# A change to a kernel

A Trainium2 kernel in Tile. Each change is traced through the code before it is run; then its result is given, and at the end why.

## The inputs

From the reference program:

~~~python
D_MODEL = 1024
BATCH = 1
SEQ = 1024
DEPTH = 1
HEAD_DIM = 64
A_Q_HEADS = 8
A_KV_HEADS = 2
B_HEADS = 8
D_MIX = (A_Q_HEADS + B_HEADS) * HEAD_DIM
A_Q_W = A_Q_HEADS * HEAD_DIM
A_KV_W = A_KV_HEADS * HEAD_DIM
B_W = B_HEADS * HEAD_DIM
D_IN = A_Q_W + 2 * A_KV_W + 3 * B_W
WINDOW = 128
BLOCK = 128
ROT_DIMS = HEAD_DIM // 4
ROPE_THETA = 500000.0
GRID_W = 64
NA_ROWS_MAX = 8
NA_COLS = 16
N_EXPERTS = 32
TOP_K = 4
D_FF = 1024
SWIGLU_LIMIT = 7.0
SWIGLU_ALPHA = 1.702
MOE_BLOCK = 128
EPS = 1e-5
NEG = -1e30
kernel_name = "hybrid_swa_natten_moe_adaln"
_first_inputs = setup_inputs
_narrow_inputs = setup_inputs
_drawn_inputs = setup_inputs
def setup_inputs(seed: int = 0) -> dict:
    key = jax.random.key(seed)
    ks = jax.random.split(key, 20)
    f32 = jnp.float32
    nrm = lambda k, shape, sc: jax.random.normal(k, shape, f32) * sc
    return {
        "x": nrm(ks[0], (BATCH, SEQ, D_MODEL), 1.0),
        "c": nrm(ks[1], (BATCH, D_MODEL), 1.0),
        "w_ada": nrm(ks[2], (DEPTH, D_MODEL, 6 * D_MODEL), D_MODEL ** -0.5),
        "b_ada": nrm(ks[3], (DEPTH, 6 * D_MODEL), 0.02),
        "w_in": nrm(ks[4], (DEPTH, D_MODEL, D_IN), D_MODEL ** -0.5),
        "sink": nrm(ks[5], (DEPTH, A_Q_HEADS), 1.0),
        "rpb": nrm(ks[6], (DEPTH, B_HEADS, 2 * NA_ROWS_MAX - 1, 2 * NA_COLS - 1), 0.5),
        "g_out_a": 1.0 + nrm(ks[7], (DEPTH, A_Q_W), 0.02),
        "g_out_b": 1.0 + nrm(ks[8], (DEPTH, B_W), 0.02),
        "w_out": nrm(ks[9], (DEPTH, D_MIX, D_MODEL), D_MIX ** -0.5),
        "w_router": nrm(ks[10], (DEPTH, D_MODEL, N_EXPERTS), D_MODEL ** -0.5),
        "b_router": nrm(ks[11], (DEPTH, N_EXPERTS), 0.01),
        "w_gate_up": nrm(ks[12], (DEPTH, N_EXPERTS, D_MODEL, 2 * D_FF), D_MODEL ** -0.5),
        "b_gate_up": nrm(ks[13], (DEPTH, N_EXPERTS, 2 * D_FF), 0.01),
        "w_down": nrm(ks[14], (DEPTH, N_EXPERTS, D_FF, D_MODEL), D_FF ** -0.5),
        "b_down": nrm(ks[15], (DEPTH, N_EXPERTS, D_MODEL), 0.01),
        "g_final": 1.0 + nrm(ks[16], (D_MODEL,), 0.02),
    }
def setup_inputs(seed=0):
    import zlib
    import numpy as np
    out = dict(_first_inputs(seed))
    spreads = {}
    factors = {}
    for name, (base, spread) in spreads.items():
        noise = np.random.default_rng([zlib.crc32(name.encode()), seed]).standard_normal(out[name].shape)
        drawn = base * np.exp(spread * noise) if base else spread * noise
        out[name] = __import__('jax').numpy.asarray(drawn.astype(out[name].dtype))
    for name, factor in factors.items():
        out[name] = (out[name] * factor).astype(out[name].dtype)
    return out
def setup_inputs(seed=0):
    out = dict(_narrow_inputs(seed))
    wider = {'sink': 6.69,
     'g_out_a': 3.14,
     'g_out_b': 3.15,
     'b_gate_up': 12.0,
     'b_down': 12.0,
     'g_final': 3.26}
    for name, times in wider.items():
        mean = out[name].mean()
        out[name] = (mean + times * (out[name] - mean)).astype(out[name].dtype)
    return out
def setup_inputs(seed=0):
    import zlib
    import numpy as np
    out = dict(_drawn_inputs(seed))
    spreads = {}
    factors = {}
    for name, (base, spread) in spreads.items():
        noise = np.random.default_rng([zlib.crc32(name.encode()), seed]).standard_normal(out[name].shape)
        drawn = base * np.exp(spread * noise) if base else spread * noise
        out[name] = __import__('jax').numpy.asarray(drawn.astype(out[name].dtype))
    for name, factor in factors.items():
        out[name] = (out[name] * factor).astype(out[name].dtype)
    return out
~~~

## The kernel

This version passes the check below. Parts that the changes do not touch are left out, as marked.

~~~python
import numpy as np
import concourse.bass as bass
from concourse import mybir
F32 = mybir.dt.float32
F32R = mybir.dt.float32r
I32 = mybir.dt.int32
U32 = mybir.dt.uint32
AF = mybir.ActivationFunctionType
ALU = mybir.AluOpType
AX = mybir.AxisListType
PSUM = bass.MemoryType.PSUM
DRAM = bass.MemoryType.DRAM
D = 1024
S = 1024
NT = 8
KD = 8
E = 32
FF = 1024
EPS = 1e-5
NEG = -1e30
LIM = 7.0
ALPHA = 1.702
PITCH = 1152
ROWS = PITCH + S
MAXITEMS = 64
# ... lines 26 to 32 stand in the diff
STEPS_AHEAD = [1, 2, 1, 1, 1, 1, 1, 1]
BEGUN = sum(STEPS_AHEAD)
def visits():
    v = []
    for r, cap in enumerate(PLAN):
        off = 0
        while off < cap:
            end = min(cap, off + 512) if r or off else AHEAD
            blocks = []
            while off < end:
                n = min(128, end - off)
                blocks.append((off, n))
# ... lines 45 to 57 stand in the diff
    for st in "HL":
        q = []
        for n, v in enumerate(vis):
            if v[0] == st:
                q += [(n, "g", f, kh) for f in range(4) for kh in range(NP)]
                if st == "H":
                    q += [(n, "d", c, kh) for c in range(2) for kh in range(NP)]
                else:
                    q += [(n, "d", c, kh) for hh in range(2) for c in range(2)
                          for kh in range(NP // 2 * hh, NP // 2 * (hh + 1))]
        streams.append(q)
    hq, lq = streams
    out, hq = hq[:ALONE], hq[ALONE:]
    moved = lambda p: 1.45 + (0.3 * len(vis[p[0]][2]) if p[1] == "d" else 0)
    rate = sum(moved(p) for p in hq + lq) / sum(cost(p) for p in hq + lq)
    i, j, ahead = 0, 0, 0.0
    while i < len(hq) or j < len(lq):
        heavy = j >= len(lq) or (i < len(hq) and ahead >= 0)
        p = hq[i] if heavy else lq[j]
        i, j = i + heavy, j + (not heavy)
        out.append(p)
        ahead += moved(p) - cost(p) * rate
    return out
def constants():
    c = {}
    c["ident"] = np.eye(128, dtype=np.float32)
    pos = np.arange(S, dtype=np.float32)
    inv = (np.float32(500000.0) ** (-np.arange(0, 16, 2, dtype=np.float32) / np.float32(16.0))).astype(np.float32)
    ang = (pos[:, None] * inv[None, :]).astype(np.float32)
    cos, sin = np.cos(ang).astype(np.float32), np.sin(ang).astype(np.float32)
    rope = np.concatenate([cos, cos, -sin, sin], axis=1).astype(np.float32)
    c["rope"] = np.ascontiguousarray(rope.reshape(NT, 128, 32).transpose(1, 0, 2))
    qi = np.arange(128)[:, None]
    kj = np.arange(384)[None, :]
    c["mask_a"] = np.where(np.abs(kj - 128 - qi) <= 128, 0.0, NEG).astype(np.float32)
    col = np.arange(64)
    cs = np.clip(col - 8, 0, 48)
    ok = (col[None, :] >= cs[:, None]) & (col[None, :] < cs[:, None] + 16)
    mc = np.where(ok, 0.0, -NEG).astype(np.float32)
    c["mask_c"] = np.concatenate([mc, mc], axis=0)
    m9 = np.zeros((128, 9, 64), np.float32)
    m9[:64, 8] = -NEG
    m9[64:, 0] = -NEG
    c["mask_i"] = m9
    c["lower"] = (np.arange(128)[:, None] < np.arange(128)[None, :]).astype(np.float32)
    c["iota_e"] = np.tile(np.arange(32, dtype=np.float32), (128, 1))
    c["iota_p"] = np.arange(128, dtype=np.float32)[:, None].copy()
    caps = np.array(PLAN, np.float32)
    c["caps"] = np.tile(caps, (128, 1)).astype(np.float32)
    dummy = np.zeros((E * PITCH, 2), np.int32)
    dummy[:, 0] = np.arange(E * PITCH) % PITCH
    c["lst0"] = dummy
    return c
class Kernel:
    def __init__(self, tc, nc, args, dbg=None):
        self.tc, self.nc = tc, nc
        self.dbg = dbg or {}
        self.__dict__.update(args)
        self.scat = []
        self.added = [[], []]
    def mm3(self, ps, lh, ll, rh, rl, start, stop):
        mm = self.nc.tensor.matmul
        mm(ps, lh, rh, start=start, stop=False)
        mm(ps, ll, rh, start=False, stop=False)
        mm(ps, lh, rl, start=False, stop=stop)
    def split(self, hi, lo, src, eng_lo=None):
        nc = self.nc
        nc.scalar.activation(hi, src, AF.Copy)
        (eng_lo or nc.vector).tensor_tensor(lo, src, hi.bitcast(F32), op=ALU.subtract)
    def run(self):
        tc, nc = self.tc, self.nc
        with tc.tile_pool(name="dr", bufs=1, space=DRAM) as dr, tc.tile_pool(name="cp", bufs=1) as cp:
            self.d_q = dr.tile([1024, S], F32, name="d_q")
            self.d_k = [dr.tile([512, S], F32, name=f"d_k{n}") for n in range(2)]
            self.d_v = [dr.tile([S, 512], F32, name=f"d_v{n}") for n in range(2)]
            self.d_b = dr.tile([120, 64 * 128], F32, name="d_b")
            self.d_mod = dr.tile([1, 4096], F32, name="d_mod")
            self.d_x2 = dr.tile([S, D], F32, name="d_x2")
            self.d_h2 = dr.tile([ROWS, D], F32, name="d_h2")
            self.d_y = [dr.tile([ROWS, 512], F32, name=f"d_y{c}") for c in range(2)]
# ... lines 138 to 156 left out
            self.oh = op.tile([128, KD, S], F32R, name="oh")
            self.ol = op.tile([128, KD, S], F32R, name="ol")
# ... lines 159 to 168 left out
    def proj_and_a(self):
        tc, nc = self.tc, self.nc
        V, A, P, T = nc.vector, nc.scalar, nc.gpsimd, nc.tensor
        with (
            tc.tile_pool(name="hp", bufs=1) as hp,
            tc.tile_pool(name="kp", bufs=1) as kp,
            tc.tile_pool(name="ps", bufs=2, space=PSUM) as ps,
        ):
            self.ps = ps
            hh = hp.tile([128, KD, S], F32R, name="hh")
            hl = hp.tile([128, KD, S], F32R, name="hl")
# ... lines 180 to 185 left out
            kh = kp.tile([128, 2, S], F32R, name="kh")
# ... lines 187 to 189 left out
            self.kA = (kh, kl, vh, vl)
            kts = []
            def k_turn(i):
                kt = kts[i]
                pt = ps.tile([128, 512], F32, name="pt", bufs=1)
                for g in range(2):
                    T.transpose(pt[:, g * 128:(g + 1) * 128],
                                kt[:, 2 * g:2 * g + 2, :].rearrange("p u d -> p (u d)"), self.idt)
                sl = slice(i * 128, (i + 1) * 128)
                self.split(kh[:, :, sl], kl[:, :, sl], pt[:, 0:256].rearrange("p (g t) -> p g t", g=2))
            def keys_values(i):
# ... lines 201 to 206 left out
                self.split(vh[:, i, :], vl[:, i, :], p[:, 128:256])
# ... lines 208 to 211 left out
            with tc.tile_pool(name="xp", bufs=1) as xp:
# ... lines 213 to 217 left out
                for z in "0,1,w0,w1,2,w2,3,w3,4,w4,5,w5,w6,w7,6,7".split(","):
                    if z[0] == "w":
                        n = int(z[1:])
                        c, kk = divmod(n, 2)
                        w = wts[n] = xp.tile([128, 4, 512], F32, name="wa", bufs=2)
                        nc.sync.dma_start(w, self.w_ada[0, kk * 512:(kk + 1) * 512, c * 512:(c + 1) * 512]
# ... lines 224 to 237 left out
                xT = xp.tile([128, KD, S], F32, name="xT")
                for i in range(NT):
# ... lines 240 to 245 left out
                    for m in range(2):
                        pt = ps.tile([128, 512], F32, name="psc")
                        for k in range(4):
                            T.transpose(pt[:, k * 128:(k + 1) * 128], junk[:, (4 * m + k) * 128:(4 * m + k + 1) * 128],
                                        self.idt)
                        A.activation(xT[:, 4 * m:4 * m + 4, i * 128:(i + 1) * 128],
                                     pt.rearrange("p (k t) -> p k t", k=4), AF.Copy)
                pc = ps.tile([128, 512], F32, name="pm", bufs=3)
                for c in range(4):
                    acc = xp.tile([128, 512], F32, name="acc", bufs=2)
                    for k in range(KD):
# ... lines 257 to 269 left out
                for t0, t1 in ((0, 128), (128, 256), (256, 512), (512, 768), (768, 1024)):
                    for k in range(KD):
# ... lines 272 to 279 left out
            with tc.tile_pool(name="pp", bufs=1, reuse_waits="tile") as pp:
# ... lines 281 to 300 left out
                sm[0] = self.scores_a(units[0], q.pop(0))
                for u in range(len(units)):
# ... lines 303 to 306 left out
                    if u + 1 < len(units):
                        sm[u + 1] = self.scores_a(units[u + 1], q.pop(u + 1))
# ... lines 309 to 312 left out
                    self.out_a(units[u], sm.pop(u))
                for _ in fill:
                    pass
    def fillers(self, ccol):
# ... lines 317 to 332 left out
        for m, (d, c0, sc) in enumerate(todo):
# ... lines 334 to 336 left out
            for f in range(2):
                for t in range(2):
                    p = ps.tile([128, 512], F32, name="pm", bufs=3)
                    fs, ts = slice(f * 128, f * 128 + 128), slice(t * 512, t * 512 + 512)
                    for k in range(KD):
# ... lines 342 to 358 left out
    def halves(self, p, sc=1.0):
        n = p.shape[1]
        hi, lo = [self.pp.tile([128, 512], F32R, name="sth", tag="st", bufs=2)[:, :n] for _ in range(2)]
        self.nc.scalar.activation(hi, p, AF.Copy, scale=sc)
        self.nc.vector.scalar_tensor_tensor(lo, p, sc, hi.bitcast(F32), op0=ALU.mult, op1=ALU.subtract)
        return hi.bitcast(F32), lo.bitcast(F32)
    def w_chunk(self, c0):
# ... lines 366 to 368 left out
        lo = pool.tile([128, KD, 256], F32R, name="wlo", bufs=bufs)
        hi = pool.tile([128, KD, 256], F32R, name="whi", bufs=bufs)
        for kk in range(2):
            ks = slice(4 * kk, 4 * kk + 4)
            raw = self.kp.tile([128, 4, 256], F32, name="wraw", bufs=2)
            self.loaded = nc.sync.dma_start(raw, self.w_in[0, kk * 512:(kk + 1) * 512, c0:c0 + 256]
                                            .rearrange("(k p) n -> p k n", p=128)).ins
            self.split(hi[:, ks, :], lo[:, ks, :], raw, nc.gpsimd if kk else nc.vector)
        return hi, lo
    def t_form(self, p, i, wh, wl, cs):
        sl = slice(i * 128, (i + 1) * 128)
        for k in range(KD):
            self.mm3(p, self.hh[:, k, sl], self.hl[:, k, sl], wh[:, k, cs], wl[:, k, cs], k == 0, k == KD - 1)
# ... lines 382 to 399 left out
    def q_turn(self, qs):
        nc, pp, ps = self.nc, self.pp, self.ps
        pt = ps.tile([128, 512], F32, name="pt", bufs=1)
        for m in range(2):
            nc.tensor.transpose(pt[:, m * 128:(m + 1) * 128], qs[:, 2 * m:2 * m + 2, :].rearrange("p u d -> p (u d)"),
                                self.idt)
        ptv = pt[:, 0:256].rearrange("p (m t) -> p m t", m=2)
# ... lines 407 to 412 left out
    def scores_a(self, unit, q):
        g, i = unit
        nc, pp, ps = self.nc, self.pp, self.ps
        V, A, T = nc.vector, nc.scalar, nc.tensor
        kh, kl, vh, vl = self.kA
# ... lines 418 to 425 left out
        for j in range(4):
            p = ps.tile([128, 512], F32, name="psc")
            qj = q[:, j // 2, j % 2, :]
            T.matmul(p[:, :w], qj, kh[:, g, ks], start=True, stop=False)
# ... lines 430 to 442 left out
    def out_a(self, unit, s):
        g, i = unit
        nc, pp, ps = self.nc, self.pp, self.ps
        A, T = nc.scalar, nc.tensor
        kh, kl, vh, vl = self.kA
# ... lines 448 to 452 left out
        def turn(n):
            pt = ps.tile([128, 512], F32, name="ptp", bufs=1)
            for j in range(4):
                T.transpose(pt[:, j * 128:(j + 1) * 128], s[:, j, n * 128:(n + 1) * 128], self.idt)
            th = pp.tile([128, 512], F32R, name="th", bufs=2)
            tl = pp.tile([128, 512], F32R, name="tl", bufs=2)
            self.split(th, tl, pt)
# ... lines 460 to 472 left out
    def ada_rest(self, ccol):
        nc, pp, ps = self.nc, self.pp, self.ps
        V = nc.vector
        for n in range(8):
            c0 = 2048 + 512 * n
            acc = pp.tile([128, 512], F32, name="aacc", bufs=1)
            for k in range(KD):
# ... lines 480 to 536 left out
    def attention_b(self, op):
        tc, nc = self.tc, self.nc
        V, A, P, T = nc.vector, nc.scalar, nc.gpsimd, nc.tensor
        with (
            tc.tile_pool(name="bp", bufs=2, reuse_waits="tile") as bp,
            tc.tile_pool(name="pb", bufs=2, space=PSUM, reuse_waits="tile") as pb,
        ):
# ... lines 544 to 557 left out
            def keys(h):
                kh = bp.tile([128, S], F32R, name="kBh")
                kl = bp.tile([128, S], F32R, name="kBl")
                for t, d in zip((kh, kl), self.d_k):
# ... lines 562 to 565 left out
                heads.setdefault(h, {}).update(q=q, kh=kh, kl=kl)
# ... lines 567 to 580 left out
            pt = pb.tile([128, 512], F32, name="ptb")
            T.transpose(pt[:, 0:8], gt, self.idt[:8, :8])
            V.tensor_copy(self.gc, pt[:, 0:8])
# ... lines 584 to 618 left out
            for u in range(-3, N):
# ... lines 620 to 623 left out
                while due and (u >= due[0][0] or u == N - 1):
                    _, k, i0 = due.pop(0)
                    self.pair_b(k, i0, o2[k], rx)
    def pair_b(self, k, i0, o, rx):
        nc = self.nc
        pt = self.pb.tile([128, 512], F32, name="ptb")
        for j in range(4):
            nc.tensor.transpose(pt[:, 128 * j:128 * j + 128], rx[i0 + j].rearrange("p u d -> p (u d)"), self.idt)
        ts = slice(128 * i0, 128 * i0 + 512)
        nc.vector.tensor_tensor(o[:, ts], o[:, ts], pt, op=ALU.mult)
# ... lines 634 to 637 left out
    def scores_b(self, h, i, hd):
        nc, bp, pb = self.nc, self.bp, self.pb
        V, A, T = nc.vector, nc.scalar, nc.tensor
        te = hd["te"]
        if i < 2:
            k0, w, b = 0, 512, te[:, 6 - 2 * i:14 - 2 * i, :]
        elif i < 6:
            k0, w, b = 128 * (i - 2), 576, hd["ti"]
        else:
            s0 = 2 if i == 6 else 0
            k0, w, b = 512, 512, te[:, s0:s0 + 8, :]
        bias = b.rearrange("p r c -> p (r c)")
        q, kh, kl = hd["q"], hd["kh"], hd["kl"]
# ... lines 651 to 653 left out
        for m in range(2):
            ks = slice(k0 + m * hw, k0 + m * hw + hw)
            T.matmul(p[:, m, :hw], q[:, ts], kh[:, ks], start=True, stop=False)
# ... lines 657 to 662 left out
        return dict(k0=k0, w=w, s=s, sm=sm)
# ... lines 664 to 667 left out
    def turn_b(self, x, rb):
        T, bp, pb = self.nc.tensor, self.bp, self.pb
        s = x["s"]
        pt = pb.tile([128, 512], F32, name="ptb")
        th = bp.tile([128, 5, 128], F32R, name="thB")
        tl = bp.tile([128, 5, 128], F32R, name="tlB")
        for n in range(4):
            T.transpose(pt[:, n * 128:(n + 1) * 128], s[:, n * 128:(n + 1) * 128], self.idt)
# ... lines 676 to 678 left out
        self.split(th[:, 0:4, :], tl[:, 0:4, :], pt.rearrange("p (n t) -> p n t", n=4))
        if x["w"] > 512:
            self.split(th[:64, 4, :], tl[:64, 4, :], o[:64, 128:256])
        x.update(o=o, th=th, tl=tl)
        self.nc.vector.reciprocal(rb, x["sm"][:, 2:3])
    def out_b(self, h, i, x, vh, vl, o2):
        nc = self.nc
        A = nc.scalar
        k0, w, o, th, tl = x["k0"], x["w"], x["o"], x["th"], x["tl"]
# ... lines 688 to 690 left out
        for n in range(nk):
            r = 64 if n == 4 else 128
            t0 = k0 // 128 + n
# ... lines 694 to 696 left out
    def out_proj(self):
        tc, nc = self.tc, self.nc
        V, A, P, T = nc.vector, nc.scalar, nc.gpsimd, nc.tensor
        idt, ones = self.idt, self.ones
        wp = tc.alloc_tile_pool(name="wo", bufs=1, reuse_waits="tile")
        wo = []
        for k in range(KD):
            raw = self.wor[k] if k < len(self.wor) else self.w_out_rows(k)
            hi = wp.tile([128, D], F32R, name=f"woh{k}")
            lo = wp.tile([128, D], F32R, name=f"wol{k}")
            self.split(hi, lo, raw, P if k % 3 == 2 else V)
            wo.append((hi, lo))
        self.ap.release()
        self.ep = tc.alloc_tile_pool(name="ep", bufs=1, side="right", reuse_waits="tile")
        with (
            tc.tile_pool(name="qp", bufs=1, side="right", reuse_waits="tile") as qp,
            tc.tile_pool(name="pq", bufs=1, space=PSUM, reuse_waits="tile") as pq,
        ):
# ... lines 715 to 720 left out
            wr = qp.tile([128, KD, 32], F32, name="wr")
# ... lines 722 to 739 left out
            ps2 = pq.tile([128, 512], F32, name="pt", bufs=1)
# ... lines 741 to 782 left out
        V, A, P = nc.vector, nc.scalar, nc.gpsimd
# ... lines 784 to 794 left out
        (V if m else P).tensor_tensor(xt, xt, ya, op=ALU.add)
# ... lines 796 to 798 left out
        V, A = nc.vector, nc.scalar
# ... lines 800 to 809 left out
    def turn_h(self, x, **_):
        nc, ya = self.nc, x["ya"]
        x["ht"] = self.qp.tile([128, KD, 128], F32, name="ht", bufs=1)
        for m in range(2):
            pt = self.pq.tile([128, 512], F32, name="pt", bufs=1)
            for k in range(4):
                nc.tensor.transpose(pt[:, k * 128:(k + 1) * 128], ya[:, (4 * m + k) * 128:(4 * m + k + 1) * 128],
                                    self.idt)
            nc.scalar.activation(x["ht"][:, 4 * m:4 * m + 4, :], pt.rearrange("p (k t) -> p k t", k=4), AF.Copy)
    def logits(self, x, wr, br, **_):
        nc = self.nc
        pr = x["pr"] = self.pq.tile([128, 512], F32, name="pr", bufs=3)
        for k in range(KD):
# ... lines 823 to 825 left out
    def top(self, x, ie, **_):
        nc, qp, pr, i = self.nc, self.qp, x["pr"], x["i"]
        V, A, P, T = nc.vector, nc.scalar, nc.gpsimd, nc.tensor
# ... lines 829 to 849 left out
    def places(self, x, macc, gd, lo32, ie, ip, **_):
        nc, qp, pr, w, oh, mk, i = self.nc, self.qp, x["pr"], x["w"], x["oh"], x["mk"], x["i"]
        V, P, T = nc.vector, nc.gpsimd, nc.tensor
# ... lines 853 to 855 left out
        V.tensor_tensor(macc, macc, mk, op=ALU.add)
# ... lines 857 to 892 left out
    def lead(self, macc, ie, oh, e):
        nc, ep = self.nc, self.ep
        V, T, P = nc.vector, nc.tensor, nc.gpsimd
# ... lines 896 to 911 left out
        raw = ep.tile([128, 4, 512], F32, name="wr0")
        self.weights(raw, reg, "g", 0, 0)
# ... lines 914 to 924 left out
        self.led = dict(reg=reg, raw=raw, ls=ls, xg=xg, bt=self.bias_rows(reg))
# ... lines 926 to 929 left out
    def weights(self, t, e, kind, c, kh):
        nc = self.nc
        rows = slice(128 * KP * kh, 128 * KP * kh + 512)
# ... lines 933 to 940 left out
    def rank(self, qp, pq, macc, ie, ip, cap, oh, e):
        nc = self.nc
        V, A, P, T = nc.vector, nc.scalar, nc.gpsimd, nc.tensor
# ... lines 944 to 957 left out
        V.tensor_scalar(w[:32, 3, :], ie[:32], col[:, 2:3], None, op0=ALU.is_equal)
        V.tensor_copy(col[:, 3:4], pc[:32, 32:33])
        T.matmul(pc[:, 64:96], ip[:32].to_broadcast([32, 128]), w[:32, 3, :], start=True, stop=True)
        V.tensor_copy(self.ord_i, pc[0:1, 64:96])
        T.matmul(pc[:, 96:128], col[:, 3:4].to_broadcast([32, 128]), w[:32, 3, :], start=True, stop=True)
        order, cnt = w[:, 4, :], w[:, 5, :]
        V.tensor_copy(w[:, 4:6, :], pc[:, 64:128].rearrange("p (a e) -> p a e", a=2))
        if "ord" in self.dbg:
            nc.sync.dma_start(self.dbg["ord"], w[:, 4:6, :])
        V.tensor_tensor(w[:, 6, :], cnt, cap, op=ALU.subtract)
        th = qp.tile([128, 8], F32, name="thr")
        V.tensor_scalar(th, ie[:, 0:8], 128.0, None, op0=ALU.mult)
        g8 = qp.tile([128, 32, 8], F32, name="g8")
        V.tensor_tensor(g8, w[:, 6, :, None].to_broadcast([128, 32, 8]), th[:, None, :].to_broadcast([128, 32, 8]),
                        op=ALU.is_gt)
        nb = w[:, 7, :]
        V.tensor_reduce(nb, g8, axis=AX.X, op=ALU.add)
        V.tensor_reduce(th[:, 0:1], nb, axis=AX.X, op=ALU.add)
        V.tensor_copy(self.n_i, th[0:1, 0:1])
        T.transpose(pc[:32, 128:256], nb, self.idt)
        nbt = qp.tile([32, 128], F32, name="nbt")
        V.tensor_copy(nbt, pc[:32, 128:256])
        tri = qp.tile([32, 32], F32, name="tri")
        V.tensor_scalar(tri, ie[:32], ip[:32], None, op0=ALU.is_gt)
        T.matmul(pc[:, 256:288], nbt, tri, start=True, stop=True)
        st = w[:, 8, :]
        V.tensor_copy(st, pc[:, 256:288])
        V.tensor_tensor(w[:, 9, :], st, nb, op=ALU.add)
        V.tensor_scalar(w[:, 9, :], w[:, 9, :], ip, None, op0=ALU.is_gt)
        V.tensor_scalar(w[:, 10, :], st, ip, None, op0=ALU.is_le)
        V.tensor_tensor(w[:, 9, :], w[:, 9, :], w[:, 10, :], op=ALU.mult)
        it = qp.tile([128, 2], F32, name="itf")
        V.tensor_tensor(w[:, 10, :], w[:, 9, :], order, op=ALU.mult)
        V.tensor_reduce(it[:, 0:1], w[:, 10, :], axis=AX.X, op=ALU.add)
        V.tensor_scalar(w[:, 11, :], st, ip, None, op0=ALU.subtract)
        V.scalar_tensor_tensor(w[:, 11, :], w[:, 11, :], -128.0, cap, op0=ALU.mult, op1=ALU.add)
        V.tensor_tensor(w[:, 11, :], w[:, 11, :], w[:, 9, :], op=ALU.mult)
        V.tensor_reduce(it[:, 1:2], w[:, 11, :], axis=AX.X, op=ALU.add)
        V.tensor_copy(self.iti, it)
    def experts(self):
        tc, nc = self.tc, self.nc
        V, A, P, T = nc.vector, nc.scalar, nc.gpsimd, nc.tensor
        RAW, HOT, LOOK = 4, 6, 5
        vis = visits()
        seq = merged(vis)
        M = len(seq)
        nxt, prev = {}, {}
        for st in "HL":
            mine = [n for n, v in enumerate(vis) if v[0] == st]
            for x, y in zip(mine, mine[1:]):
                nxt[x], prev[y] = y, x
        regs, raw, cooked, lists, blk, biases, late = {}, {}, {}, {}, {}, {}, []
        xs, hs, accs = {}, {}, {}
        self.pe_time = 0.0
        led = self.led
        regs[0] = led["reg"]
        assert seq[0] == (0, "g", 0, 0)
        lv = self.d_l.rearrange("(e s) t -> e s t", e=E)
        wp = tc.alloc_tile_pool(name="wp", bufs=1, reuse_waits="tile")
        ph = tc.alloc_tile_pool(name="ph", bufs=1, space=PSUM, side="right", reuse_waits="tile")
        no_mates = lambda: [([], []), ([], [])]
        pos = {p: m for m, p in enumerate(seq)}
        self.held = [[-4, self.ep, 0], [-3, wp, 1], [-2, None, 2], [-1, None, 3]]
        def reg(n):
            if n not in regs:
                r = vis[n][1]
                regs[n] = nc.sync.value_load(self.ord_i[0:1, r:r + 1], min_val=0, max_val=E - 1)
            return regs[n]
        def load(m):
            n, kind, c, kh = seq[m]
            if kh % (NP // 2):
                return
            held = self.held if m >= ALONE else self.held[:2]
            slot = min(held, key=lambda x: x[0])
            slot[0] = pos[n, kind, c, kh + NP // 2 - 1]
            if m == 0:
                t = led["raw"]
            else:
                t = (slot[1] or lp).tile([128, 4, 512], F32, name="wr%d" % slot[2])
                self.weights(t, reg(n), kind, c, kh)
# ... lines 1038 to 1043 stand in the diff
            A.activation(hi, w, AF.Copy)
            for eng, cs in ((V, slice(0, 352)), (P, slice(352, 512))):
                eng.tensor_tensor(lo[:, :, cs], w[:, :, cs], hi[:, :, cs].bitcast(F32), op=ALU.subtract)
            cooked[m] = (hi, lo)
        def get_lists(n):
            st, r, blocks = vis[n]
            e = reg(n)
# ... lines 1051 to 1057 stand in the diff
        def get_bias(n):
            st = vis[n][0]
            if span(vis[n]):
                bt = led["bt"] if n == 0 else self.bias_rows(reg(n))
                pt = scratch(n == 0)
                T.transpose(pt[:, 0:16], bt, self.idt[:16, :16])
                bias = wp.tile([128, 16], F32, name="biasC", bufs=2)
                V.tensor_copy(bias[:, 0:8], pt[:, 0:8])
                V.tensor_scalar(bias[:, 8:16], pt[:, 8:16], 1.0, None, op0=ALU.add)
                biases[n] = bias
                return
            bias = lp.tile([128, 2048], F32, name="bias" + st)
            nc.sync.dma_start(bias[0:1, :], self.b_gate_up[0][bass.ds(reg(n), 1), :])
            P.partition_broadcast(bias, bias[0:1, :])
            biases[n] = bias
        def get_rows(n, j):
            st, r, blocks = vis[n]
            off, nt = blocks[j]
            ls = lists[n][j]
            xg = self.ep.tile([128, D], F32, name="xg", bufs=2)
            P.indirect_dma_start(out=xg[:nt], out_offset=None, in_=self.d_h2,
                                 in_offset=bass.IndirectOffsetOnAxis(ap=ls[:nt, 0:1], axis=0))
            blk.setdefault(n, []).append(dict(n=n, j=j, nt=nt, ls=ls, xg=xg))
        def scratch(early=False):
            if early:
                return ph.tile([128, 512], F32, name="accH", bufs=4)
            return pw.tile([128, 512], F32, name="pt", bufs=2)
        def turn(src, dst, nt, k0, early=False):
            n = src.shape[1] // 128
            hi, lo = dst
            step = 512 // nt
            for m in range(0, n, step):
                c = min(step, n - m)
                pt = scratch(early)
# ... lines 1092 to 1099 stand in the diff
                t = wp.tile([128, 8192], F32R, name=name + st)
            else:
# ... lines 1102 to 1107 stand in the diff
                            w[:, 1, :, o - blocks[0][0]:o - blocks[0][0] + nt]) for o, nt in blocks]
            full = sum(b[1] > 64 for b in blocks) * 128
            w = t[:, 0:2 * KD * full].rearrange("p (u k t) -> p u k t", u=2, k=KD) if full else None
            for o, nt in blocks:
                if nt > 64:
                    out.append((None, w[:, 0, :, at:at + nt], w[:, 1, :, at:at + nt]))
                    at += 128
                else:
                    q = t[:, 2 * KD * full:2 * KD * full + 2 * KD * nt].rearrange("p (k t) -> p k t", k=KD)
                    out.append((q, q[:, :, 0:nt], q[:, :, nt:2 * nt]))
            return w, out
        def xform(b):
            n, j = b["n"], b["j"]
            if j == 0:
                xs[n] = parts("x", n)
            turn(b["xg"][:b["nt"]], xs[n][1][j][1:], b["nt"], 0, n == 0)
        def glu_w(n, f, j, pg, pu):
            sp = span(vis[n])
            if f == j == 0:
                hs[n] = parts("h", n)
            kk = 2 * f + j
            bc = biases[n]
            g = wp.tile([128, 512], F32, name="t", bufs=3)[:, :sp]
            a = wp.tile([128, 512], F32, name="sg", bufs=2)[:, :sp]
            u = wp.tile([128, 512], F32, name="t", bufs=3)[:, :sp]
            V.tensor_scalar(g, pg[:, :sp], bc[:, kk:kk + 1], LIM, op0=ALU.add, op1=ALU.min)
            A.activation(a, g, AF.Sigmoid, scale=ALPHA)
            V.tensor_scalar(u, pu[:, :sp], bc[:, 8 + kk:9 + kk], LIM + 1.0, op0=ALU.add, op1=ALU.min)
            V.tensor_tensor(a, a, g, op=ALU.mult)
            V.scalar_tensor_tensor(a, u, 1.0 - LIM, a, op0=ALU.max, op1=ALU.mult)
            w, blocks = hs[n]
            full = sum(b[1] for b in vis[n][2] if b[1] > 64)
            self.split(w[:, 0, kk, :full], w[:, 1, kk, :full], a[:, :full])
            if full < sp:
                _, hi, lo = blocks[-1]
                self.split(hi[:, kk, :], lo[:, kk, :], a[:, full:])
        def glu(b, p, f):
            nt = b["nt"]
            if len(late) == 4:
                settle(*late[0][1:3])
            t = wp.tile([128, 512], F32, name="t", bufs=3)[:nt]
# ... lines 1149 to 1158 stand in the diff
            V.tensor_tensor(a, a, t[:, 0:256], op=ALU.mult)
            V.scalar_tensor_tensor(a, t[:, 256:512], 1.0, a, op0=ALU.add, op1=ALU.mult)
            if f == b["j"] == 0:
                hs[b["n"]] = parts("h", b["n"])
            late.append((self.pe_time + 8.0, b, f, a))
        def settle(b=None, f=-1):
            for x in list(late):
                if x[0] <= self.pe_time or (x[1] is b and x[2] <= f):
                    late.remove(x)
                    turn(x[3], hs[x[1]["n"]][1][x[1]["j"]][1:], x[1]["nt"], 2 * x[2])
        def leave(b, p, c):
            nt = b["nt"]
# ... lines 1171 to 1180 stand in the diff
            mine, before = b["mates"][c]
            others = [o for o in self.added[c] if o not in mine]
            before += others
            for o in mine:
                tc.declare_no_dep(s.ins, o.ins, reason="other rows")
            for o in before:
                tc.add_manual_dep(s.ins, o.ins.name, mybir.DependencyInfo(
                    mybir.DependencyClass.Sync, mybir.DependencyReason.DATA), reason="accumulation")
            mine.append(s)
            self.added[c] = [o for o in self.added[c] if o in mine] + [s]
        def mm(m):
            n, kind, c, kh = seq[m]
            st = vis[n][0]
            hi, lo = cooked.pop(m)
            mm = T.matmul
            def bank():
                if st == "H":
                    return ph.tile([128, 512], F32, name="accH", bufs=4)
                return pw.tile([128, 512], F32, name="accL", bufs=2)
            if kind == "g" and span(vis[n]):
                sp = span(vis[n])
                x = xs[n][0]
                if kh == 0:
                    accs[n] = [bank() for _ in range(4)]
                for j in range(2):
                    for u in range(2):
                        ws = slice(256 * u + 128 * j, 256 * u + 128 * j + 128)
                        p = accs[n][2 * j + u][:, :sp]
                        for k in range(KP):
                            kk = KP * kh + k
                            mm(p, hi[:, k, ws], x[:, 0, kk, :], start=kk == 0, stop=False)
                            mm(p, hi[:, k, ws], x[:, 1, kk, :], start=False, stop=False)
                            mm(p, lo[:, k, ws], x[:, 0, kk, :], start=False, stop=kk == 7)
                    if kh == NP - 1:
                        glu_w(n, c, j, accs[n][2 * j], accs[n][2 * j + 1])
                self.pe_time += pe_cost(vis[n], "g")
                settle()
                return
            for b in blk[n]:
                nt = b["nt"]
                if kind == "d":
                    settle(b, (KP * kh + KP - 1) // 2)
                if kh == 0:
                    b["p", kind, c] = bank()
                p = b["p", kind, c]
                w, lh, ll = (xs if kind == "g" else hs)[n][1][b["j"]]
                if nt > 64:
# ... lines 1228 to 1233 stand in the diff
                        if kk < 7:
                            mm(p[:2 * nt], w[:, kk, :], hi[:, k, :], start=kk == 0, stop=False)
# ... lines 1236 to 1242 stand in the diff
        first = [min(n for n, v in enumerate(vis) if v[0] == st) for st in "HL"]
        todo = {}
        blk[0] = [dict(n=0, j=j, nt=128, ls=led["ls"][j], xg=led["xg"][j], mates=no_mates()) for j in range(AHEAD // 128)]
        for b in blk[0]:
            xform(b)
            b["mates"] = blk[0][0]["mates"]
        get_bias(0)
        nl = 0
        while nl < 2 * NP // 2:
            load(nl)
            nl += 1
        for m in range(LOOK):
            cook(m)
            if m % 2:
                load(nl)
                nl += 2
        for m in range(M):
            if m == BEGUN:
                lp = tc.alloc_tile_pool(name="lp", bufs=1, side="right", reuse_waits="tile")
                pw = tc.alloc_tile_pool(name="pw", bufs=1, space=PSUM, reuse_waits="tile")
                while nl < m + RAW * NP // 2:
                    load(nl)
                    nl += 1
                n = first[1]
                get_lists(n)
                for j in range(len(vis[n][2])):
                    get_rows(n, j)
                    xform(blk[n][j])
                get_bias(n)
                mates = no_mates()
                for b in blk[n]:
                    b["mates"] = mates
                for n in first:
                    get_lists(nxt[n])
            n, kind, c, kh = seq[m]
            if m + LOOK < M:
                cook(m + LOOK)
            mm(m)
            if m < BEGUN:
                if (m + LOOK) % 2 and nl < ALONE:
                    load(nl)
                    nl += 2
                yield
            elif nl < M:
                load(nl)
                nl += 1
            if n in nxt:
                q = nxt[n]
                nb = len(vis[q][2])
                at = todo.setdefault(n, 0)
                if kind == "g" and c == 3 and kh == NP - 2:
                    if q in nxt:
                        get_lists(nxt[q])
                    get_rows(q, 0)
                if kind == "d":
                    if at < nb:
                        if at + 1 < nb:
                            get_rows(q, at + 1)
                        xform(blk[q][at])
                    if at == 0:
                        get_bias(q)
                    if at == 2 * NP - 1:
                        mates = no_mates()
                        for b in blk[q]:
                            b["mates"] = mates
                    todo[n] = at + 1
        for p in (pw, lp, ph, wp):
            p.release()
    def rest(self):
        tc, nc = self.tc, self.nc
        V, A, P, T = nc.vector, nc.scalar, nc.gpsimd, nc.tensor
        with (
            tc.tile_pool(name="rp", bufs=1) as rp,
            tc.tile_pool(name="pr", bufs=1, space=PSUM) as pr,
        ):
            end = nc.values_load(self.n_i[0:1, 0:1], min_val=0, max_val=MAXITEMS)
            nc.sync.dma_start(self.d_it, self.iti)
            with tc.For_i(0, end, 1) as i:
                it = rp.tile([1, 2], I32, name="it")
                nc.sync.dma_start(it, self.d_it[bass.ds(i, 1), :])
# ... lines 1323 to 1334 left out
                def transposed(src):
                    t = rp.tile([128, KD, 128], F32, name="t", bufs=2)
                    for m in range(2):
                        pt = pr.tile([128, 512], F32, name="pt", bufs=2)
                        for k in range(4):
                            T.transpose(pt[:, k * 128:(k + 1) * 128], src[:, (4 * m + k) * 128:(4 * m + k + 1) * 128],
                                        self.idt)
                        V.tensor_copy(t[:, 4 * m:4 * m + 4, :], pt.rearrange("p (k t) -> p k t", k=4))
                    return t
                xt = transposed(x)
                for f in range(4):
                    w = rp.tile([128, KD, 512], F32, name="w", bufs=2)
# ... lines 1347 to 1352 left out
                    for k in range(KD):
                        T.matmul(p, xt[:, k, :], w[:, k, :], start=k == 0, stop=k == KD - 1)
# ... lines 1355 to 1365 left out
                for c in range(2):
                    w = rp.tile([128, KD, 512], F32, name="w", bufs=2)
# ... lines 1368 to 1370 left out
                    for k in range(KD):
                        T.matmul(p, ht[:, k, :], w[:, k, :], start=k == 0, stop=k == KD - 1)
# ... lines 1373 to 1389 left out
        V, A, P = nc.vector, nc.scalar, nc.gpsimd
# ... lines 1391 to 1424 left out
~~~

## The check

Each version is built for the chip and then run in the instruction-level simulator with its race detector on. The run must end, and the outputs must be finite and agree with the reference within bounds. A version can fail by a data race, a semaphore race, a deadlock, NaN or inf, wrong values, a read of memory that it has not written, or a refusal by the build. The simulator fills memory that was never written with NaN and refuses most reads of bytes that still belong to an earlier tile. Tile gives a tile its slot at its first write; tiles of one tag take their slots in the order in which the code first writes them, while other ready work may be reordered; a deadlock over slots is found when the kernel is built.

## Change 1, to the kernel above

~~~diff
--- before.py
+++ after.py
@@ -26,7 +26,7 @@
 STEPS = 25
 KP = 2
 NP = 8 // KP
-PLAN = [576, 464, 448, 320, 288, 256, 256, 256, 192, 192] + [128] * 8 + [64] * 14
+PLAN = [576, 464, 448, 320, 288, 256, 256, 256, 192, 192] + [128] * 8 + [64] * 7 + [32] * 7
 LEAD = 4
 AHEAD = 256
 ALONE = 16
@@ -45,13 +45,19 @@
                 off += n
             v.append(("H" if len(blocks) > 1 else "L", r, blocks))
     return v
+def plain(v):
+    return v[2][-1][1] <= 32 and len(v[2]) == 1
 def span(v):
     n = sum(b[1] for b in v[2])
     return n if n >= 256 else 0
+def groups(v, nt):
+    return (0, 32, 64, 96) if plain(v) else (0, nt) if nt <= 64 else (0,)
+def block_cost(v, nt):
+    return KP * (0.65 if nt > 64 else 0.25 if plain(v) else 0.44)
 def pe_cost(v, kind):
     if kind == "g" and span(v):
         return 12 * KP * max(span(v), 256) / 2400
-    return sum((0.65 if b[1] > 64 else 0.44) * KP for b in v[2]) + 0.12 * len(v[2])
+    return sum(block_cost(v, b[1]) for b in v[2]) + 0.12 * len(v[2])
 def merged(vis):
     cost = lambda p: pe_cost(vis[p[0]], p[1])
     streams = []
@@ -1038,6 +1044,9 @@
             for q in range(NP // 2):
                 raw[n, kind, c, kh + q] = t[:, KP * q:KP * (q + 1), :]
         def cook(m):
+            if plain(vis[seq[m][0]]):
+                cooked[m] = (raw.pop(seq[m]), None)
+                return
             lo = wp.tile([128, KP, 512], F32R, name="wl", bufs=HOT)
             hi = wp.tile([128, KP, 512], F32R, name="wh", bufs=HOT)
             w = raw.pop(seq[m])
@@ -1051,7 +1060,7 @@
             ls = []
             for off, nt in blocks:
                 t = wp.tile([128, 2], I32, name="ls" + st, bufs=12 if st == "H" else 8)
-                for p0 in (0, nt) if nt <= 64 else (0,):
+                for p0 in groups(vis[n], nt):
                     nc.sync.dma_start(t[p0:p0 + nt], lv[bass.ds(e, 1), off:off + nt, :].rearrange("a s t -> (a s) t"))
                 ls.append(t)
             lists[n] = ls
@@ -1092,8 +1101,11 @@
                 for k in range(c):
                     T.transpose(pt[:, k * nt:(k + 1) * nt], src[:, (m + k) * 128:(m + k + 1) * 128],
                                 self.idt[:nt, :nt])
-                self.split(hi[:, k0 + m:k0 + m + c, :], lo[:, k0 + m:k0 + m + c, :],
-                           pt[:, :c * nt].rearrange("p (k t) -> p k t", k=c))
+                pt = pt[:, :c * nt].rearrange("p (k t) -> p k t", k=c)
+                if lo is None:
+                    V.tensor_copy(hi[:, k0 + m:k0 + m + c, :], pt)
+                else:
+                    self.split(hi[:, k0 + m:k0 + m + c, :], lo[:, k0 + m:k0 + m + c, :], pt)
         def parts(name, n):
             st, r, blocks = vis[n]
             if st == "H":
@@ -1102,6 +1114,9 @@
                 t = lp.tile([128, 2048], F32R, name=name + st)
             sp = span(vis[n])
             out, at = [], 0
+            if plain(vis[n]):
+                w = t.bitcast(F32)[:, 0:KD * 32].rearrange("p (k t) -> p k t", k=KD)
+                return w, [(w, w, None)]
             if sp and name == "x":
                 w = t[:, 0:2 * KD * sp].rearrange("p (u k t) -> p u k t", u=2, k=KD)
                 return w, [(None, w[:, 0, :, o - blocks[0][0]:o - blocks[0][0] + nt],
@@ -1149,10 +1164,10 @@
             a = wp.tile([128, 256], F32, name="a", bufs=4)[:nt]
             bv = biases[b["n"]].rearrange("p (u n) -> p u n", u=2)[:, :, 256 * f:256 * f + 256]
             t2 = t.rearrange("p (u n) -> p u n", u=2)
-            o = nt if nt <= 64 else 0
+            *more, o = groups(vis[b["n"]], nt)
             V.tensor_tensor(t2, p[o:o + nt].rearrange("p (u n) -> p u n", u=2), bv[o:o + nt], op=ALU.add)
-            if o:
-                V.tensor_tensor(t, p[0:nt], t, op=ALU.add)
+            for o in more:
+                V.tensor_tensor(t, p[o:o + nt], t, op=ALU.add)
             V.tensor_scalar(t[:, 0:256], t[:, 0:256], LIM, None, op0=ALU.min)
             V.tensor_scalar(t[:, 256:512], t[:, 256:512], LIM, -LIM, op0=ALU.min, op1=ALU.max)
             A.activation(a, t[:, 0:256], AF.Sigmoid, scale=ALPHA)
@@ -1171,10 +1186,10 @@
             yt = lp.tile([128, 512], F32, name="y", bufs=3)
             y = yt[:nt]
             g = b["ls"].bitcast(F32)[:, 1:2]
-            o = nt if nt <= 64 else 0
+            *more, o = groups(vis[b["n"]], nt)
             A.activation(y, p[o:o + nt], AF.Copy, scale=g[o:o + nt])
-            if o:
-                V.scalar_tensor_tensor(y, p[0:nt], g[0:nt], y, op0=ALU.mult, op1=ALU.add)
+            for o in more:
+                V.scalar_tensor_tensor(y, p[o:o + nt], g[o:o + nt], y, op0=ALU.mult, op1=ALU.add)
             s = P.indirect_dma_start(
                 out=self.d_y[c], out_offset=bass.IndirectOffsetOnAxis(ap=b["ls"][:nt, 0:1], axis=0),
                 in_=y, in_offset=None, compute_op=ALU.add)
@@ -1228,6 +1243,11 @@
                     for k in range(KP):
                         kk = KP * kh + k
                         self.mm3(p[:nt], lh[:, kk, :], ll[:, kk, :], hi[:, k, :], lo[:, k, :], kk == 0, kk == 7)
+                elif plain(vis[n]):
+                    for k in range(KP):
+                        kk = KP * kh + k
+                        o = 32 * (kk % 4)
+                        mm(p[o:o + nt], w[:, kk, :], hi[:, k, :], start=kk < 4, stop=kk >= 4)
                 else:
                     for k in range(KP):
                         kk = KP * kh + k
@@ -1236,7 +1256,7 @@
                         mm(p[:nt], lh[:, kk, :], lo[:, k, :], start=False, stop=False)
                         if kk == 7:
                             mm(p[:2 * nt], w[:, kk, :], hi[:, k, :], start=False, stop=True)
-                self.pe_time += (0.65 if nt > 64 else 0.44) * KP
+                self.pe_time += block_cost(vis[n], nt)
                 settle()
                 if kh == NP - 1:
                     (glu if kind == "g" else leave)(b, p, c)
~~~

### Trace

1. The hunks, in order.
   - `PLAN`: the last 14 ranks of 64 become 7 of 64 and 7 of 32.
   - New `plain`, `groups`, `block_cost`; `pe_cost` uses the last one, so `merged` may order pieces differently.
   - `cook`: a plain piece stays in its raw fp32 tile (`wr0`..`wr3`), with no `wh`/`wl`.
   - `get_lists`: the tile `lsL` is filled at partitions 0, 32, 64, 96 for plain.
   - `turn`: with `lo is None`, a single `tensor_copy` from `pt`.
   - `parts`: a plain view of the first 256 words of `xL`/`hL` as F32.
   - `glu`, `leave`: sums over four PSUM quadrants instead of two halves.
   - `mm`: plain matmuls into quadrant `32 * (kk % 4)` of `accL`; `pe_time` uses `block_cost`.

2. `PLAN`: 10 + 8 + 7 + 7 = 32 entries, equal to E. For cap 32, `visits` gives off 0, end 32 and blocks `[(0, 32)]`, stream "L", plain. Cap 288 gives 128, 128, 32: its last block is 32 but `len(v[2]) == 1` is false, and its span is 288, so it keeps the H path. Caps 576, 464, 448, 320 end in blocks of 64, 80, 64, 64. Overflow starts at `cap` through `c["caps"]`, which is built from the same `PLAN`; a start of 32 plus seven steps of 128 plus 128 rows ends at 1056, below PITCH 1152. The count of items is capped by 32 experts plus 4096/128 = 64 blocks at most, which `MAXITEMS` covers.

3. Is `lo` used anywhere when None? In `mm`, `hi, lo = cooked.pop(m)` gives (raw slice, None), and the plain branch is reached because nt = 32 fails `nt > 64`; it reads only `w` and `hi`. `turn` gets `xs[n][1][j][1:]` = (w, None), and for h `hs[...][1:]` likewise. Closed.

4. Plain transposes: nt = 32, step = 16, n = 8, so one trip with c = 8 writes `pt` columns 0..255 with `idt[:32, :32]`. The copy fills `w[:, 0:8, :]`, [128, 8, 32], bytes 0..1023 of the tile. For h, src has 256 columns, n = 2, k0 = 2f: f = 0 fills 0..1, f = 3 fills 6..7. `settle(b, (KP * kh + KP - 1) // 2)` gives f <= 0, 1, 2, 3 before kk 0..1, 2..3, 4..5, 6..7. Every k is written before its read.

5. Accumulation in `accL`: kh = 0 has kk 0, 1 with start at partitions 0, 32; kh = 1 has kk 2, 3 at 64, 96; kh = 2 has kk 4, 5 adding at 0, 32; kh = 3 has kk 6, 7 adding at 64, 96. Does the start at 32 clear the group at 0? The Trainium skill's PSUM page puts the zero region at the bank times the quadrants written, so each start clears its own quadrant. M = 32 fills a quadrant exactly. Both operands are F32 (the raw tile is F32 and `w` is bitcast to F32), and 96 is a legal column tile. The sums are right: kk and kk+4 in each quadrant, added later.

6. Raw tile lifetime. A plain raw tile is now read by `mm(m)`, not by `cook(m)` five pieces earlier, while `load(nl)` runs at nl = m + 8 with four slots of two pieces. Can a load need a slot whose reader stands later in the code? With two streams, two partly read tiles plus three begun ones can overlap m+1..m+7, so the minimum slot position may be m+1 or m+2. The load then waits for that matmul. That matmul reads pieces loaded before m + 8, and at most two of the four held tiles can end beyond m + 7, so the slot picked ends at m + 7 or before. No cycle through this load is visible, and a slot is granted only after the later reader's release. Lines of `reg` and `get_bias` add loads whose consumers come much later. No deadlock is shown.

7. `get_lists`: for plain, four DMAs put the same 32 rows (token and gate) at 0, 32, 64, 96, so `g[96:128]` is written before use, and the indirect DMAs use `ls[:32]`, also written.

8. `glu` for plain: `*more, o` gives more = [0, 32, 64], o = 96. The first add reads `p[96:128]` in PSUM and `bv[96:128]` in SBUF; `partition_broadcast` filled all 128 partitions of bias. One SBUF input, output at partition 0. The next three read `p[o:o+32]` in PSUM and `t` at SBUF partition 0: again a single SBUF input and a single PSUM input. Legal.

9. `leave` for plain: `A.activation(y, p[96:128], AF.Copy, scale=g[96:128])` is a ScalarE instruction. Then, for o in 0, 32, 64:
   `V.scalar_tensor_tensor(y, p[o:o + nt], g[o:o + nt], y, op0=ALU.mult, op1=ALU.add)`.
   Its SBUF inputs are the pointer scalar `g` and in1 `y`. `yt[:nt]` starts at partition 0. Trip o = 0: scalar at 0, y at 0, equal. Trip o = 32: scalar at 32, y at 0. Trip o = 64: scalar at 64, y at 0. Is that allowed? The Trainium skill's page on VectorE perf modes says that the compiler back end compares the start partitions of the SBUF inputs, pointer scalar included, for `scalar_tensor_tensor` among others, and refuses the instruction with NCC_IBIR297 when they differ. The exemption there is for a pointer scalar in PSUM; `g` is a view of `lsL`, an SBUF tile. The old form put the only nonzero offset on the ScalarE instruction and kept `g[0:nt]` with `y`, so it never met this rule. Nothing in the printed lines moves `g` to partition 0 for these trips.

10. Does the path get built? The loop over `seq` unrolls every visit, and the seven cap-32 ranks each reach `leave` at kh = 3 for c = 0 and 1. So 7 * 2 * 2 = 28 such instructions are emitted, whatever the data.

11. Weighing: sums, lists, banks, overflow and slot order hold on the printed lines. The one fault is independent of schedule and comes at build time: a `scalar_tensor_tensor` with SBUF inputs at 32 (or 64) and at 0. The forecast is a refusal by the build. The remaining doubt is whether this check's build applies that comparison; if it does not, the arithmetic would come out right.

Verdict before the run: the build refuses it (chance of passing: 21 in 100).

### Result

The version passed the check.

## Why change 1 passed

A near version read memory that it had not written, or went out of bounds:

~~~text
RuntimeError: Attempt to read data for psum tensor accH_19707 (id: 892) accessed memory that's potentially conflicting with
  - accH_18780 (line 1213, 
~~~

From that version to this one:

~~~diff
--- before.py
+++ after.py
@@ -51,12 +51,12 @@
     n = sum(b[1] for b in v[2])
     return n if n >= 256 else 0
-def groups(nt):
-    return (0,) if nt > 64 else (0, 64) if nt > 32 else (0, 32, 64, 96)
-def block_cost(nt):
-    return KP * (0.65 if nt > 64 else 0.44 if nt > 32 else 0.25)
+def groups(v, nt):
+    return (0, 32, 64, 96) if plain(v) else (0, nt) if nt <= 64 else (0,)
+def block_cost(v, nt):
+    return KP * (0.65 if nt > 64 else 0.25 if plain(v) else 0.44)
 def pe_cost(v, kind):
     if kind == "g" and span(v):
         return 12 * KP * max(span(v), 256) / 2400
-    return sum(block_cost(b[1]) for b in v[2]) + 0.12 * len(v[2])
+    return sum(block_cost(v, b[1]) for b in v[2]) + 0.12 * len(v[2])
 def merged(vis):
     cost = lambda p: pe_cost(vis[p[0]], p[1])
@@ -1061,5 +1061,5 @@
             for off, nt in blocks:
                 t = wp.tile([128, 2], I32, name="ls" + st, bufs=12 if st == "H" else 8)
-                for p0 in groups(nt):
+                for p0 in groups(vis[n], nt):
                     nc.sync.dma_start(t[p0:p0 + nt], lv[bass.ds(e, 1), off:off + nt, :].rearrange("a s t -> (a s) t"))
                 ls.append(t)
@@ -1165,5 +1165,5 @@
             bv = biases[b["n"]].rearrange("p (u n) -> p u n", u=2)[:, :, 256 * f:256 * f + 256]
             t2 = t.rearrange("p (u n) -> p u n", u=2)
-            *more, o = groups(nt)
+            *more, o = groups(vis[b["n"]], nt)
             V.tensor_tensor(t2, p[o:o + nt].rearrange("p (u n) -> p u n", u=2), bv[o:o + nt], op=ALU.add)
             for o in more:
@@ -1187,5 +1187,5 @@
             y = yt[:nt]
             g = b["ls"].bitcast(F32)[:, 1:2]
-            *more, o = groups(nt)
+            *more, o = groups(vis[b["n"]], nt)
             A.activation(y, p[o:o + nt], AF.Copy, scale=g[o:o + nt])
             for o in more:
@@ -1257,5 +1257,5 @@
                         if kk == 7:
                             mm(p[:2 * nt], w[:, kk, :], hi[:, k, :], start=False, stop=True)
-                self.pe_time += block_cost(nt)
+                self.pe_time += block_cost(vis[n], nt)
                 settle()
                 if kh == NP - 1:
~~~

The place that could most easily break is the 32-row last block of the cap-288 rank. Its blocks are 128, 128, 32, so `plain` is false and its stream is "H". In `mm` its down pieces take the last branch, which writes `p[:nt]` and `p[:2 * nt]`, partitions 0 to 63 of an `accH` bank.

`leave` must sum exactly those halves. `return (0, 32, 64, 96) if plain(v) else (0, nt) if nt <= 64 else (0,)` gives it (0, 32), so `A.activation` reads `p[32:64]` and VectorE reads `p[0:32]`. Only the seven cap-32 ranks get four groups, and their `mm` branch writes all four quadrants of `accL`.

The near version chose by size alone: `(0, 64) if nt > 32 else (0, 32, 64, 96)`. The 288 block then read `p[96:128]`, which its own tile never wrote. The message names a read of `accH_19707` meeting the bytes of an earlier `accH_18780`. The instruction is likely the activation in `leave`, since this rank's gate pieces go through `glu_w`. Blocks of 64 get (0, 64) in both versions.

The deciding rule comes from the code and the message: the reader's groups must equal the partitions that the matmul branch wrote.

On a chip. No chip run of this version is shown, and a pass in the simulator leaves that open.

The trace in hindsight. The forecast was wrong at step 9. It took the page's compiler back end check, NCC_IBIR297, for one that refuses these instructions in this build. The quoted `V.scalar_tensor_tensor(y, p[o:o + nt], g[o:o + nt], y, ...)` does have SBUF inputs at 32 or 64 and at 0, yet the version built and passed. The skill page and this result disagree unless the check omits that back end test. The 28 instructions were emitted, and the build did not refuse them. Each has only one SBUF tensor input, so the page's hang model does not make it an A. The passing version keeps this form.

Step 2 found the non-plain 32-row block and stopped. No step compared its `groups` result with `p[:2 * nt]`, although the printed `visits`, `groups` and `mm` show that the two agree. Step 11 named the doubt about whether this build applies the comparison, yet the verdict still gave passing only 21 in 100.

To carry over. When a layout is chosen by block kind, enumerate every block of the same size in the other kind and match the partitions read with those its matmul branch writes. Keep a page's account of a compiler back end refusal separate from what this build is shown to refuse.
